# A change to a kernel

A Trainium2 kernel in raw Bass. Each change is traced through the code before it is run; then its result is given, and at the end why.

## The inputs

From the reference program:

~~~python
D_MODEL = 1024
BATCH = 1
SEQ = 256
DEPTH = 2
MEM_LEN = 256
HEAD_DIM = 128
A_HEADS = 8
B_HEADS = 8
A_WIDTH = A_HEADS * HEAD_DIM
B_WIDTH = B_HEADS * HEAD_DIM
EVEN_WIDTH = A_WIDTH + B_WIDTH
EVEN_IN = 3 * A_WIDTH + 3 * B_WIDTH + EVEN_WIDTH
C_WIDTH = D_MODEL
C_BLOCKS = 8
C_BLOCK_DIM = C_WIDTH // C_BLOCKS
CONV_WIDTH = 4
RG_C = 8.0
D_HEADS = 8
D_WIDTH = D_HEADS * HEAD_DIM
ODD_WIDTH = C_WIDTH + D_WIDTH
ODD_IN = C_WIDTH + 3 * D_WIDTH + ODD_WIDTH
HGRN_CHUNK = 32
RET_CHUNK = 64
MOBA_BLOCK = 256
MOBA_TOPK = 3
MOBA_QCHUNK = 16
ROPE_THETA = 500000.0
ROPE_DIM = HEAD_DIM // 4
RET_THETA = 10000.0
XA_HEADS = 4
XA_HEAD_DIM = 128
XA_WIDTH = XA_HEADS * XA_HEAD_DIM
N_EVEN = (DEPTH + 1) // 2
N_ODD = DEPTH // 2
EPS = 1e-6
kernel_name = 'hybrid_hgrn2_moba_rglru_retention'
~~~

The reference program's inputs, by name, type and shape:

~~~text
x: float32 [1, 256, 1024]
mem: float32 [1, 256, 1024]
positions: int32 [1, 256]
hgrn_lb_logits: float32 [3, 1024]
ev_norm: float32 [1, 1024]
ev_w_in: float32 [1, 1024, 8192]
ev_hgrn_gain: float32 [1, 1024]
ev_w_out: float32 [1, 2048, 1024]
od_norm: float32 [1, 1024]
od_w_in: float32 [1, 1024, 6144]
od_conv_w: float32 [1, 4, 1024]
od_conv_b: float32 [1, 1024]
od_rg_wa: float32 [1, 8, 128, 128]
od_rg_ba: float32 [1, 1024]
od_rg_wx: float32 [1, 8, 128, 128]
od_rg_bx: float32 [1, 1024]
od_rg_lambda: float32 [1, 1024]
od_ret_gain: float32 [1, 1024]
od_ret_bias: float32 [1, 1024]
od_w_out: float32 [1, 2048, 1024]
xa_norm: float32 [2, 1024]
xa_mem_norm: float32 [2, 1024]
xa_wq: float32 [2, 1024, 512]
xa_wkv: float32 [2, 1024, 1024]
xa_wo: float32 [2, 512, 1024]
final_norm: float32 [1024]
~~~

## The kernel

This version passes the check below. Parts that the changes do not touch are left out, as marked.

~~~python
from contextlib import ExitStack
import numpy as np
import concourse.bass as bass
from concourse import mybir
F32 = mybir.dt.float32
F32R = mybir.dt.float32r
I32 = mybir.dt.int32
ALU = mybir.AluOpType
ACT = mybir.ActivationFunctionType
AX_X = mybir.AxisListType.X
P = 128
S = 256
D = 1024
KC = D // P
# ... lines 15 to 22 left out
FAR = 1e6
ROUND = 1.5 * 2.0 ** 23
TWO_PI_A = 6.28125
# ... lines 26 to 34 stand in the diff
    N_ROWS += _rows
C_INV_RET, C_INV_MOBA, C_SIGN_RET, C_SIGN_MOBA, C_LOG_G, N_CONST = 0, 1, 2, 3, 4, 12
SLABS = []
# ... lines 38 to 62 left out
def hybrid_trunk(nc, I, out):
    with ExitStack() as ctx:
        def sb(name, shape, dt=F32):
            return ctx.enter_context(nc.sbuf_tensor(name, shape, dt))
        def sem(name):
            return ctx.enter_context(nc.semaphore(name))
# ... lines 69 to 73 left out
        y_hi = sb("y_hi", [P, 2 * KC, S], F32R)
        y_lo = sb("y_lo", [P, 2 * KC, S], F32R)
# ... lines 76 to 83 left out
        prm_rows = sb("prm_rows", [P, 2, P])
        prm = sb("prm", [P, N_ROWS])
        const = sb("const", [P, N_CONST])
        ident = sb("ident", [P, P])
# ... lines 88 to 96 left out
        dist = sb("dist", [P, 3 * P])
        dmask = sb("dmask", [P, 4, 3 * P])
# ... lines 99 to 101 left out
        st = sb("stats", [P, 64])
# ... lines 103 to 107 left out
        packed = dmask[:, :, :].rearrange("p h c -> p (h c)")[:, 0:4 * S].rearrange("p (w t) -> p w t", w=4)
# ... lines 109 to 111 left out
        square_hi = y_hi[:, 12:16, :].rearrange("p k t -> p (k t)")
        square_lo = y_lo[:, 12:16, :].rearrange("p k t -> p (k t)")
        kx = scan_mask[:, :].rearrange("p (h t) -> p h t", h=4)
        proj = [ctx.enter_context(nc.psum_tensor(f"proj{i}", [P, 512], F32)) for i in range(4)]
        head = [ctx.enter_context(nc.psum_tensor(f"head{i}", [P, 512], F32)) for i in range(4)]
# ... lines 117 to 122 left out
        bank_free = [sem(f"bank_free{i}") for i in range(4)]
        x_landed = [sem(f"x_landed{t}") for t in range(T)]
        a_squared = sem("a_squared")
        mem_landed = sem("mem_landed")
        gain_landed = sem("gain_landed")
        prm_landed = sem("prm_landed")
        pos_landed = sem("pos_landed")
        rg_landed = [sem(f"rg_landed{g}") for g in range(2)]
        fgain_landed = sem("fgain_landed")
        out_landed = sem("out_landed")
        masks_filled = sem("masks_filled")
        masks_ready = sem("masks_ready")
        prm_turned = sem("prm_turned")
        prm_ready = sem("prm_ready")
# ... lines 137 to 162 left out
        z_ready = sem("z_ready")
        v_ready = sem("v_ready")
# ... lines 165 to 170 stand in the diff
        b_ready = sem("b_ready")
        exps_ready = sem("exps_ready")
# ... lines 173 to 178 left out
        att_ready = sem("att_ready")
# ... lines 180 to 204 left out
        dmask_ready = sem("dmask_ready")
# ... lines 206 to 213 left out
        def blocks(i):
            return W[:, i, :].rearrange("p (h t) -> p h t", h=4)
        def pairs(i):
            return W[:, i, :].rearrange("p (h r c) -> p h r c", h=4, r=4)
        def param(name, k):
            c = PARAM_AT[name] + k
            return prm[:, c:c + 1]
# ... lines 221 to 252 left out
        def bank(n, u, half=0):
            return proj[2 * ((TURN[n] + half) % 2) + u]
# ... lines 255 to 262 left out
        def y_src(i):
            if i == 5:
                return late_row.rearrange("p (h t) -> p h t", h=4)
            return blocks((4, 4, 3, 3, 2, None, 2, 2)[i])
        def param_rows(eng, name, rows, landed):
            src = I[name]
            src = (src.rearrange("(k p) -> k p", p=P) if len(src.shape) == 1 else
                   src.rearrange("a (k p) -> (a k) p", p=P) if len(src.shape) == 2 else
                   src.rearrange("a b (k p) -> (a b k) p", p=P))
            r = PARAM_AT[name]
            t = r // P
            eng.dma_start(prm_rows[r - P * t:r - P * t + rows, t, :], src).then_inc(landed, 16)
        def turned_at(k):
            return head[k % 4][:, S * (k // 4):S * (k // 4) + S]
        def conv_out(g):
            if g:
                return v_sb[:, :, :].rearrange("p t c -> p (t c)").rearrange("p (h t) -> p h t", h=4)
            return blocks(2)
        block = ctx.enter_context(nc.Block())
        @block.sync
        def _(sp):
            for t in range(T):
                sp.dma_start(x_sb[:, t, :], I["x"][0][P * t:P * t + P, :]).then_inc(x_landed[t], 16)
            def first_quarter(q):
                sp.dma_start(raw_quarter(0, q), dram_slab(0)[:, :, P * q:P * q + P]).then_inc(first_landed[q], 16)
            first_quarter(0)
# ... lines 289 to 296 stand in the diff
                    sp.wait_ge(lo_ready, 4 * (n - 1))
                if n == slab("B", "z", 0):
                    sp.dma_start(mem_rows, I["mem"][0].rearrange("(t p) d -> p t d", p=P)).then_inc(mem_landed, 16)
                if n == slab("C", "x", 0):
                    for m, name in enumerate(("od_rg_wa", "od_rg_wx")):
                        for g in range(2):
                            sp.dma_start(rg_w[:, 2 * g + m], I[name][0][4 * g:4 * g + 4].rearrange(
                                "h i j -> i h j")).then_inc(rg_landed[g], 16)
                sp.dma_start(raw[:, n % 2, :].rearrange("p (k c) -> p k c", k=4 if SLABS[n][2] == "W" else KC),
                             dram_slab(n)).then_inc(w_landed[n % 2], 16)
            sp.wait_ge(turned, 4 * 5)
            sp.dma_start(fgain, I["final_norm"].rearrange("(a d) -> a d", a=1).broadcast_to([P, D])
                         ).then_inc(fgain_landed, 16)
            sp.wait_ge(fin_ready, 1)
            sp.dma_start(out[0][0:P, 512:1024], x_sb[:, 0, 512:1024]).then_inc(out_landed, 16)
            sp.wait_ge(fin_ready, 2)
            sp.dma_start(out[0][0:P, 0:512], x_sb[:, 0, 0:512]).then_inc(out_landed, 16)
            sp.wait_ge(fin_ready, 3)
            sp.dma_start(out[0][P:S, 512:1024], x_sb[:, 1, 512:1024]).then_inc(out_landed, 16)
            sp.wait_ge(out_landed, 16 * 4)
        @block.gpsimd
        def _(pool):
            pool.memset(ident[:], 0.0)
            pool.drain()
# ... lines 321 to 328 stand in the diff
            pool.wait_ge(masks_filled, 1)
            for c in (0, 2 * P):
# ... lines 331 to 334 left out
            pool.iota(dist[:, 0:S], pattern=[[1, S]], base=0, channel_multiplier=-1,
                      allow_small_or_imprecise_dtypes=True)
            pool.iota(dist[:, S:3 * P], pattern=[[1, P]], base=0, channel_multiplier=-1,
# ... lines 338 to 342 left out
            pool.affine_select(out=dist[:, 0:S], in_=dist[:, 0:S], compare_op=ALU.is_ge, fill=FAR, base=0,
                               pattern=[[1, S]], channel_multiplier=-1)
            pool.affine_select(out=dist[:, S:3 * P], in_=dist[:, S:3 * P], compare_op=ALU.is_ge, fill=FAR, base=0,
# ... lines 346 to 348 left out
            pool.tensor_copy(avg[:], zs[:, 0, 0:P])
            pool.memset(att[:], 0.0)
# ... lines 351 to 357 stand in the diff
                pool.wait_ge(exps_ready, 3 * g + 3)
                f = chunk_decay
# ... lines 360 to 366 left out
                pool.tensor_tensor(pairs(1)[:, :, 0:4:2, :], pairs(0)[:, :, 0:4:2, :],
                                   f[:, :, 1:8:4, :].broadcast_to([P, 4, 2, 64]), ALU.mult)
# ... lines 369 to 389 stand in the diff
                pool.wait_ge(x_added, 12 + 2 * t + c + 1)
                pool.tensor_tensor(W[:, 2 + t, 512 * c:512 * c + 512], x_sb[:, t, 512 * c:512 * c + 512],
# ... lines 392 to 397 left out
        def _(act):
            def ahead(n, q):
# ... lines 400 to 408 left out
                act.activation(ring_quarter(w_hi, n, q), raw_quarter(n, q), ACT.Copy).then_inc(hi_ready, 1)
            def square_half(i, src, c):
                if i > 1 and c == 0:
                    act.wait_ge(inv_ready, i - 1)
                for t in range(T):
                    act.drain()
                    last = act.activation(junk[:, 0:512], src[:, t, 512 * c:512 * c + 512], ACT.Square,
                                          accum_out=st[:, 2 * c + t:2 * c + t + 1])
                last.then_inc(sumsq, 1)
            def root(i):
                act.wait_ge(inv_ready, i)
                act.activation(st[:, 6:8], st[:, 4:6], ACT.Sqrt).then_inc(rstd_ready, 1)
            def xT_high(i, j0, gain, gk):
                for k in range(KC):
# ... lines 423 to 426 left out
                    act.activation(xT_hi[:, k, :], turned_at(k), ACT.Copy,
                                   scale=param(gain, gk + k)).then_inc(xT_hi_ready, 1)
            def mn_high(layer):
                for k in range(KC):
                    act.activation(y_hi[:, k, :], memT[:, k, :], ACT.Copy,
                                   scale=param("xa_mem_norm", KC * layer + k)).then_inc(mn_hi_ready, 1)
            def silu(n):
                i = {"A": 0, "B": 2, "C": 4, "D": 6}[SLABS[n][0]] + SLABS[n][3]
                filled(act, n, 1)
                if i:
                    act.wait_ge(y_ready, i)
# ... lines 438 to 442 left out
            def copy_bank(n, u, dst, s):
                filled(act, n, u)
                act.activation(dst, bank(n, u)[:], ACT.Copy).then_inc(s, 1)
# ... lines 446 to 449 left out
            def y_high(i):
                G = i % 4
                act.wait_ge(y_ready, i + 1)
                act.activation(y_hi[:, 4 * G:4 * G + 4, :], y_src(i), ACT.Copy).then_inc(y_hi_ready, 1)
            def half_row_squares(t):
# ... lines 455 to 457 left out
                act.activation(junk[:, 0:w], x_sb[:, t, 0:w], ACT.Square, accum_out=st[:, t:t + 1])
            def root_of_row(t):
                act.drain()
                act.wait_ge(half_ms, t + 1)
                act.activation(st[:, 4 + t:5 + t], st[:, t:t + 1], ACT.Sqrt, scale=1.0 / D,
                               bias=st[:, 62 + t:63 + t]).then_inc(row_root, 1)
            act.dma_start(prm_rows[0:KC, 0, :], I["ev_norm"].rearrange("a (k p) -> (a k) p", p=P)
# ... lines 465 to 469 left out
            act.wait_ge(prm_turned, 1)
            act.activation(prm[:, 0:KC], proj[2][:, 0:KC], ACT.Copy).then_inc(prm_ready, 1)
            root_of_row(1)
            act.wait_ge(first_landed[0], 16)
            act.activation(ring_quarter(w_hi, 0, 0)[:, 0:4, :], raw_quarter(0, 0)[:, 0:4, :], ACT.Copy).then_inc(first_hi, 1)
            act.drain()
            xT_high(0, 0, "ev_norm", 0)
            act.wait_ge(first_landed[1], 16)
            act.activation(ring_quarter(w_hi, 0, 1), raw_quarter(0, 1), ACT.Copy).then_inc(hi_ready, 2)
            ahead(-1, 3)
# ... lines 480 to 486 stand in the diff
            act.activation(soft[:, 2, :], soft[:, 1, :], ACT.Exp, scale=-1.0).then_inc(soft_exp, 1)
            def square_parts(u):
                act.activation(square_hi[:, 512 * u:512 * u + 512], head[u][:], ACT.Square)
                act.activation(W[:, 5, 512 * u:512 * u + 512], head[u][:], ACT.Square).then_inc(o_square, 1)
# ... lines 491 to 494 left out
            def rstd_a(g):
                for u in range(2):
                    act.wait_ge(ms_psum, 2 * g + u + 1)
                    act.activation(W[:, 5, 512 * u:512 * u + 512], head[2 + u][:], ACT.Ln, bias=st[:, 60:61])
                act.drain()
                act.activation(wview(5), wview(5), ACT.Exp, scale=-0.5).then_inc(o_rstd, 1)
# ... lines 501 to 504 left out
            def stage_a(g):
# ... lines 506 to 515 left out
                act.preload_act_table_set("natural_log_exp_and_others")
# ... lines 517 to 523 left out
                act.wait_ge(b_ready, g + 1)
                act.activation(wview(0), wview(2), ACT.Exp, scale=-1.0).then_inc(exps_ready, 1)
                act.activation(chunk_decay[:], chunk_sum[:], ACT.Exp).then_inc(exps_ready, 1)
# ... lines 527 to 532 stand in the diff
                ahead(q, 2)
                ahead(q, 3)
                ahead(z, 0)
# ... lines 536 to 542 left out
            def softmax_exp(i, h, moba):
                act.wait_ge(row_max, i)
                for t in range(T):
# ... lines 546 to 550 left out
                    src = pr if moba else head[h][:, 256 * t:256 * t + 256]
                    act.activation(pr, src, ACT.Exp, bias=st[:, 24 + c:25 + c], scale=SCALE,
                                   accum_out=st[:, 32 + c:33 + c]).then_inc(probs, 1)
            def turn_rows_packed(n, u, w, s):
# ... lines 555 to 557 left out
                for h in range(2):
                    a = 64 * u + 32 * h
                    act.activation(packed[a:a + 32, 2 * w, :], bank(n, u)[0:32, S * h:S * h + S], ACT.Copy)
                copy_bank(n, u, W[:, w, 512 * u:512 * u + 512], s)
            def stage_b(g):
# ... lines 563 to 569 left out
                if g:
                    y_high(2)
# ... lines 572 to 574 left out
                if g == 0:
                    act.preload_act_table_set("natural_log_exp_and_others")
# ... lines 577 to 594 left out
                if g:
                    for j in range(4):
                        act.wait_ge(turned, 4 + j + 1)
                        act.activation(memT[:, j:KC:4, :], head[j][:].rearrange("p (k t) -> p k t", k=2),
                                       ACT.Copy).then_inc(memT_ready, 1)
# ... lines 600 to 612 left out
            def cross_high(layer, u):
                act.wait_ge(o_psum, 8 + 2 * layer + (4 if layer else 0) + u + 1)
                act.activation(y_hi[:, KC + 2 * u:KC + 2 * u + 2, :], head[u][:].rearrange("p (h t) -> p h t", h=2),
                               ACT.Copy).then_inc(y_hi_ready, 1)
            def query(nq, h):
                act.wait_ge(quarter_used, 4 * nq + h + 1)
                act.activation(blocks(0)[:, h, :], bank(nq, h % 2, h // 2)[:, 0:S], ACT.Copy).then_inc(q_rows, 1)
# ... lines 620 to 651 left out
            def last_cross():
# ... lines 653 to 660 left out
                act.preload_act_table(ACT.Exp)
# ... lines 662 to 684 left out
            def out_stage(name, layer, i):
# ... lines 686 to 688 left out
                ahead(n, 1)
                if layer == 0:
# ... lines 691 to 696 stand in the diff
                    y_high(7)
                ahead(n, 3)
                ahead(n + 1, 0)
                if layer == 0:
                    y_high(3)
# ... lines 702 to 737 left out
            xT_high(2, 12, "od_norm", 0)
            def silu_of_c(g):
                silu(slab("C", "z", g))
            def gate(g, m):
                name, s = (("od_rg_ba", rgate_ready), ("od_rg_bx", igate_ready))[m]
                if g:
                    act.wait_ge(h_ready if m else root_used, g)
                for h in range(4):
                    if h % 2 == 0:
                        act.wait_ge(gates_psum, 4 * g + 2 * m + h // 2 + 1)
                    last = act.activation(blocks(3 + m)[:, h, :], head[2 * m + h // 2][:, S * (h % 2):S * (h % 2) + S],
                                          ACT.Sigmoid, bias=param(name, 4 * g + h))
                last.then_inc(s, 1)
            def decays(g):
                act.preload_act_table(ACT.Exp)
                act.drain()
                act.wait_ge(soft_ready, 1)
                for h in range(4):
                    act.activation(blocks(5)[:, h, :], blocks(3)[:, h, :], ACT.Exp,
                                   scale=soft[:, 7, 4 * g + h:4 * g + h + 1])
            def tanhs(g):
                act.drain()
                for h in range(4):
                    last = act.activation(blocks(3)[:, h, :], blocks(3)[:, h, :], ACT.Tanh,
                                          scale=soft[:, 6, 4 * g + h:4 * g + h + 1])
                last.then_inc(decay_ready, 1)
# ... lines 764 to 769 stand in the diff
                def rows(u):
                    filled(act, cx, u)
                    if g:
                        act.wait_ge(xf_ready, 2 * g)
                    act.activation(cxp[:, 2 * u:2 * u + 2, 3:S + 3], bank(cx, u)[:].rearrange("p (h t) -> p h t", h=2),
                                   ACT.Copy).then_inc(cx_ready, 1)
# ... lines 776 to 787 left out
                rows(0)
                ahead(cx, 3)
                rows(1)
# ... lines 791 to 796 stand in the diff
                    root_c(0)
                ahead(z, 3)
                gate(g, 0)
            def rstd_d(g):
                for u in range(2):
                    act.wait_ge(ms_psum, 4 + 2 * g + u + 1)
# ... lines 803 to 814 stand in the diff
                    last = act.activation(rope_tmp[a:a + 64, 2 * u:2 * u + 2, :],
                                          bank(n, u)[b:b + 64, :].rearrange("p (h t) -> p h t", h=2), ACT.Copy)
                last.then_inc(halves_swapped, 1)
            def stage_d(g):
# ... lines 819 to 827 left out
                else:
                    silu(slab("D", "z", 0))
# ... lines 830 to 837 stand in the diff
                    y_high(6)
                ahead(k, 1)
# ... lines 840 to 842 left out
                act.wait_ge(q_ready, 2 + 2 * g + 1)
                swap_halves(k, 0)
# ... lines 845 to 858 stand in the diff
                ahead(v, 3)
                ahead(z, 0)
                ahead(z, 1)
                ahead(z, 2)
                if g == 0:
                    y_high(5)
                ahead(z, 3)
                if g == 0:
                    act.wait_ge(h_ready, 2)
# ... lines 868 to 874 stand in the diff
            stage_d(1)
            out_stage("OUT1", 1, 4)
            last_cross()
            act.preload_act_table(ACT.Sqrt)
            def last_square(i, t, c0, width, acc):
                act.wait_ge(x_added, 12 + i)
                act.drain()
                act.activation(junk[:, 0:width], x_sb[:, t, c0:c0 + width], ACT.Square, scale=D ** -0.5,
                               accum_out=st[:, acc:acc + 1]).then_inc(last_sumsq, 1)
            def root_of_tile(t):
                act.wait_ge(early_ms, t + 1)
                act.drain()
                act.activation(st[:, 6 + t:7 + t], st[:, 2 + t:3 + t], ACT.Sqrt,
                               bias=st[:, 4 + t:5 + t]).then_inc(last_root, 1)
# ... lines 889 to 897 left out
            act.activation(x_sb[:, 1, 0:512], W[:, 3, 0:512], ACT.Copy, scale=st[:, 9:10]).then_inc(fin_act, 1)
# ... lines 899 to 901 left out
        def _(dve):
            def ahead(n, q):
# ... lines 904 to 907 left out
                dve.tensor_tensor(ring_quarter(w_lo, n, q), raw_quarter(n, q),
                                  ring_quarter(w_hi, n, q).bitcast(F32), ALU.subtract).then_inc(lo_ready, 1)
            def rstd(i, wait=True):
                dve.wait_ge(sumsq, 2 * (i + 1))
                dve.tensor_tensor(st[:, 4:6], st[:, 0:2], st[:, 2:4], ALU.add)
                dve.drain()
                dve.tensor_scalar(st[:, 4:6], st[:, 4:6], 1.0 / D, EPS, ALU.mult, ALU.add)
                dve.drain()
                dve.reciprocal(st[:, 4:6], st[:, 4:6]).then_inc(inv_ready, 1)
# ... lines 917 to 928 left out
            def xT_low(i, gain, gk):
                for k in range(KC):
                    dve.wait_ge(xT_hi_ready, KC * i + k + 1)
                    dve.scalar_tensor_tensor(out=xT_lo[:, k, :], in0=turned_at(k),
                                             scalar=param(gain, gk + k), in1=xT_hi[:, k, :].bitcast(F32),
                                             op0=ALU.mult, op1=ALU.subtract).then_inc(xT_lo_ready, 1)
            def mn_low(layer, use, ks):
                for k in ks:
                    dve.wait_ge(mn_hi_ready, KC * use + k + 1)
                    dve.scalar_tensor_tensor(out=y_lo[:, k, :], in0=memT[:, k, :],
                                             scalar=param("xa_mem_norm", KC * layer + k),
                                             in1=y_hi[:, k, :].bitcast(F32),
                                             op0=ALU.mult, op1=ALU.subtract).then_inc(mn_lo_ready, 1)
# ... lines 942 to 957 left out
            def half_row_mean(t):
                dve.wait_ge(x_landed[t], 16)
                w = 768 if t else 512
                dve.tensor_tensor_reduce(out=junk[:, w:1024], in0=x_sb[:, t, w:1024], in1=x_sb[:, t, w:1024],
                                         scale=1.0, scalar=0.0, op0=ALU.mult, op1=ALU.add, accum_out=st[:, 2 + t:3 + t])
# ... lines 963 to 972 left out
            dve.tensor_scalar(diag, ident[:], st[:, 6:7], None, ALU.mult).then_inc(diag_ready, 1)
# ... lines 974 to 982 left out
            dve.wait_ge(prm_ready, 1)
# ... lines 984 to 986 left out
            dve.tensor_tensor(ring_quarter(w_lo, 0, 1), raw_quarter(0, 1), ring_quarter(w_hi, 0, 1).bitcast(F32),
                              ALU.subtract).then_inc(lo_ready, 2)
            ahead(-1, 3)
            ahead(slab("A", "f", 0), 0)
            dve.wait_ge(prm_ready, 2)
# ... lines 992 to 1068 left out
            def square_low(i):
                for u in range(2):
                    sq = W[:, 5, 512 * u:512 * u + 512]
                    dve.wait_ge(o_square, 2 * i + u + 1)
                    dve.tensor_tensor(square_lo[:, 512 * u:512 * u + 512], sq, square_hi[:, 512 * u:512 * u + 512].bitcast(F32),
                                      ALU.subtract).then_inc(square_split, 1)
# ... lines 1075 to 1079 left out
            def gated_a(g):
# ... lines 1081 to 1087 left out
                dve.tensor_tensor(blocks(4), blocks(4), zs[:], ALU.mult).then_inc(y_ready, 1)
            def stage_a(g):
# ... lines 1090 to 1110 left out
                for h in range(4):
                    last = dve.tensor_tensor(b[:, h, 0:NCH:2, :], b[:, h, 0:NCH:2, :],
                                             chunk_sum[:, h, 0:NCH:2, :].broadcast_to([P, NCH // 2, HGRN_CHUNK]),
                                             ALU.subtract)
# ... lines 1115 to 1124 left out
                if g:
                    dve.wait_ge(y_lo_ready, g)
# ... lines 1127 to 1137 left out
                dve.tensor_tensor(pairs(2)[:, :, 2:4, :], pairs(4)[:, :, 2:4, :],
                                  half_decay[:, :, 2:4, :].broadcast_to([P, 4, 2, 64]), ALU.mult
# ... lines 1140 to 1145 stand in the diff
                    dve.wait_ge(masks_ready, 3)
                for h in range(4):
                    dve.wait_ge(att_psum, 4 * g + h + 1)
                    dve.copy_predicated(att[:, h, :], seen[:], head[h][:, 0:3 * P]).then_inc(att_ready, 1)
# ... lines 1150 to 1152 left out
            def rope_moba(w, ready, done, cnt, n, q):
# ... lines 1154 to 1162 left out
                for h in range(4):
                    a = 32 * h
                    last = dve.tensor_tensor(blocks(w)[0:32, h, :], x[a:a + 32, :], y[a:a + 32, :], ALU.add)
                last.then_inc(done, 1)
            def softmax_max(i, h, moba):
                dve.wait_ge(scores, i)
                if moba:
                    for t in range(T):
# ... lines 1171 to 1173 left out
                        dve.tensor_tensor_reduce(out=sc, in0=head[h][:, a:b], in1=causal[:, a:b], scale=1.0,
                                                 scalar=3 * NEG, op0=ALU.add, op1=ALU.max,
                                                 accum_out=st[:, 16 + c:17 + c])
                else:
                    dve.tensor_reduce(st[:, 16 + 2 * h:18 + 2 * h], head[h][:].rearrange("p (t k) -> p t k", t=2),
                                      AX_X, ALU.max)
                dve.drain()
                dve.tensor_scalar(st[:, 24 + 2 * h:26 + 2 * h], st[:, 16 + 2 * h:18 + 2 * h], -SCALE, None, ALU.mult
                                  ).then_inc(row_max, 2)
            def softmax_norm(i, h, moba):
                dve.wait_ge(probs, i)
                dve.reciprocal(st[:, 40 + 2 * h:42 + 2 * h], st[:, 32 + 2 * h:34 + 2 * h])
                dve.drain()
                for t in range(T):
# ... lines 1188 to 1190 left out
                    last = dve.tensor_scalar(pr, pr, st[:, c:c + 1], None, ALU.mult)
                last.then_inc(probs_norm, 1)
            def gated_b(g):
                dve.wait_ge(z_ready, 2 * (3 + g))
                for u in range(2):
                    dve.wait_ge(o_psum, 4 + 2 * g + u + 1)
                    last = dve.tensor_tensor(W[:, 3, 512 * u:512 * u + 512], head[u][:],
                                             zs[:, 2 * u:2 * u + 2, :].rearrange("p h t -> p (h t)"), ALU.mult)
                last.then_inc(y_ready, 1)
            def stage_b(g):
# ... lines 1201 to 1224 left out
                dve.wait_ge(y_lo_ready, 2 + g)
# ... lines 1226 to 1238 left out
            def cross_low(i, u):
                dve.wait_ge(y_hi_ready, i)
                dve.tensor_tensor(y_lo[:, KC + 2 * u:KC + 2 * u + 2, :], head[u][:].rearrange("p (h t) -> p h t", h=2),
                                  y_hi[:, KC + 2 * u:KC + 2 * u + 2, :].bitcast(F32), ALU.subtract
                                  ).then_inc(y_lo_ready, 1)
            def first_cross():
# ... lines 1245 to 1267 left out
                for u in range(2):
                    cross_low(4 + u + 1, u)
            def last_cross():
# ... lines 1271 to 1281 left out
                softmax_max(12 + 2, 1, False)
                ahead(nq, 2)
# ... lines 1284 to 1295 stand in the diff
                ahead(n, 1)
                if layer:
# ... lines 1298 to 1332 left out
            xT_low(2, "od_norm", 0)
            def conv(g, u):
                cxp = wview(0, 2)[:, 0:4 * (S + 3)].rearrange("p (h t) -> p h t", h=4)
                xf = conv_out(g)
                dve.wait_ge(cx_ready, 2 * g + u + 1)
                dve.drain()
                for h in (2 * u, 2 * u + 1):
                    dve.tensor_scalar(xf[:, h, :], cxp[:, h, 0:S], param("od_conv_w", 4 * g + h),
                                      param("od_conv_b", 4 * g + h), ALU.mult, ALU.add)
                for j in range(1, 4):
                    dve.drain()
                    for h in (2 * u, 2 * u + 1):
                        last = dve.scalar_tensor_tensor(out=xf[:, h, :], in0=cxp[:, h, j:j + S],
                                                        scalar=param("od_conv_w", KC * j + 4 * g + h),
                                                        in1=xf[:, h, :], op0=ALU.mult, op1=ALU.add)
                last.then_inc(xf_ready, 1)
            def one_minus_a2(g):
                dve.wait_ge(a_squared, g + 1)
# ... lines 1351 to 1353 left out
            def gated_c(g):
# ... lines 1355 to 1361 left out
                dve.tensor_tensor(row, row, zs[:].rearrange("p h t -> p (h t)"), ALU.mult).then_inc(y_ready, 1)
# ... lines 1363 to 1381 left out
            def rope_full(n, u, w, done, i):
                dve.wait_ge(halves_swapped, i)
                src = bank(n, u)[:].rearrange("p (h t) -> p h t", h=2)
                dst = blocks(w)[:, 2 * u:2 * u + 2, :]
# ... lines 1386 to 1390 left out
            def gated_d(g):
                dve.wait_ge(o_rstd, 3 + g)
                if g:
                    dve.wait_ge(y_lo_ready, 9)
                for h in range(4):
                    dve.scalar_tensor_tensor(out=blocks(2)[:, h, :], in0=head[h // 2][:, S * (h % 2):S * (h % 2) + S],
                                             scalar=param("od_ret_gain", 4 * g + h), in1=blocks(4)[:, h, :],
# ... lines 1398 to 1400 left out
                for h in range(4):
                    last = dve.scalar_tensor_tensor(out=blocks(2)[:, h, :], in0=blocks(2)[:, h, :],
                                                    scalar=param("od_ret_bias", 4 * g + h), in1=zs[:, h, :],
                                                    op0=ALU.add, op1=ALU.mult)
                last.then_inc(y_ready, 1)
            def decayed(g, hs):
                for h in hs:
                    i = 4 * g + h
                    dve.wait_ge(dmask_ready, i + 1)
                    dve.wait_ge(att_psum, 8 + i + 1)
                    dve.tensor_tensor(att[:, h, :], head[h][:, 0:384], dmask[:, h, :], ALU.mult).then_inc(att_ready, 1)
# ... lines 1412 to 1420 left out
            def stage_d(g):
                q, k, v, z = (slab("D", c, g) for c in "qkvz")
                ahead(q, 0)
                ahead(q, 1)
                if g:
# ... lines 1426 to 1431 stand in the diff
                rope_full(q, 1, 0, q_ready, 4 * g + 2)
                ahead(k, 2)
# ... lines 1434 to 1459 left out
            def factor(t):
                dve.wait_ge(last_root, t + 1)
                dve.reciprocal(st[:, 8 + t:9 + t], st[:, 6 + t:7 + t]).then_inc(last_rstd, 1)
            def scaled(t, c):
                dve.tensor_scalar(x_sb[:, t, 512 * c:512 * c + 512], W[:, 2 + t, 512 * c:512 * c + 512],
                                  st[:, 8 + t:9 + t], None, ALU.mult).then_inc(fin_ready, 1)
# ... lines 1466 to 1474 left out
            dve.tensor_scalar(st[:, 4:5], st[:, 0:1], EPS, None, ALU.add).then_inc(early_ms, 1)
# ... lines 1476 to 1480 left out
            add_last(5, 1, 768, head[2][:, 0:256])
# ... lines 1482 to 1485 left out
            dve.tensor_scalar(st[:, 5:6], st[:, 1:2], st[:, 10:11], EPS, ALU.add, ALU.add).then_inc(early_ms, 1)
# ... lines 1487 to 1492 left out
        def _(pe):
# ... lines 1494 to 1571 left out
            def warm_up(n):
                for _ in range(n):
                    pe.matmul(proj[3][:, 0:P], ident[:], ident[:], start=True, stop=True)
# ... lines 1575 to 1577 left out
            pe.transpose(proj[2][:, 0:KC], prm_rows[0:KC, 0, :], ident[0:KC, 0:KC]).then_inc(prm_turned, 1)
# ... lines 1579 to 1582 left out
            def second_tile_turned(b):
                pe.wait_ge(row_normed, b // 2 + 1)
                for k in (b, b + 4):
                    last = pe.transpose(turned_at(k)[:, P:S], mem_rows[:, 1, P * k:P * k + P], ident[:])
# ... lines 1587 to 1621 left out
                    last = pe.matmul(dst, wl[:, k, :], xT_hi[:, k, :], start=False, stop=(k == KC - 1))
                last.then_inc(quarter_used, 1)
            def first_slab(n):
# ... lines 1625 to 1636 stand in the diff
                    last = values_out(h, [(0, 0, S, att[:, h, 0:S]), (1, P, P, att[:, h, S:3 * P])])
                    if h % 2:
                        last.then_inc(o_psum, 1)
            def mean_square(u):
                pe.matmul(head[2 + u][:], avg[:], square_hi[:, 512 * u:512 * u + 512], start=True, stop=False)
                pe.matmul(head[2 + u][:], avg[:], square_lo[:, 512 * u:512 * u + 512], start=False, stop=True
# ... lines 1643 to 1647 left out
            def stage_a(g):
# ... lines 1649 to 1653 left out
                    slab_t(i)
                    slab_f(q)
# ... lines 1656 to 1667 stand in the diff
                        pe.matmul(head[h][:, S * t:S * t + P], W[:, 0, c:c + P], W[:, 4, c:c + P],
                                  start=True, stop=True)
# ... lines 1670 to 1672 left out
                for h in range(4):
                    for t in range(T):
                        pe.matmul(head[h][0:64, S * t + 64:S * t + P], pairs(1)[:, h, 2 * t, :],
                                  pairs(1)[:, h, 2 * t + 1, :], start=True, stop=True)
                for h in range(4):
                    c = S * h
                    pe.matmul(head[h][:, P:S], W[:, 2, c:c + P], W[:, 2, c + P:c + S], start=True, stop=True
# ... lines 1680 to 1682 left out
                pe.wait_ge(att_ready, 4 * g + 4)
                out_a(g)
            def values_out(h, spans):
                dst = head[h // 2][:, S * (h % 2):S * (h % 2) + S]
# ... lines 1687 to 1690 left out
            def turn_probs_b(g):
                for h in range(4):
                    pe.wait_ge(probs_norm, 4 * g + h + 1)
                    for c in range(3):
                        last = pe.transpose(head[h][:, P * c:P * c + P],
                                            wview(2, 2)[:, 384 * h + P * c:384 * h + P * c + P], ident[:])
# ... lines 1697 to 1705 left out
            def stage_b(g):
# ... lines 1707 to 1713 left out
                else:
# ... lines 1715 to 1721 left out
                    pe.wait_ge(y_ready, 3)
# ... lines 1723 to 1729 left out
                pe.wait_ge(y_ready, 2 + g)
# ... lines 1731 to 1736 left out
            def out_proj(name, layer):
                n = slab(name, (0, 0))
                done = 4 if layer == 0 else 10
                pe.wait_ge(y_lo_ready, done - 2)
# ... lines 1741 to 1751 left out
                pe.wait_ge(y_lo_ready, done)
# ... lines 1753 to 1776 left out
            def first_cross():
# ... lines 1778 to 1797 left out
                for q in range(4):
                    if q < 2:
                        pe.wait_ge(y_lo_ready, 5 + q)
                    quarter_t(no, q, y_hi, y_lo, KC + 2 * (q % 2), half=q // 2)
            def last_cross():
# ... lines 1803 to 1828 left out
                pe.wait_ge(y_lo_ready, 11)
# ... lines 1830 to 1836 left out
                pe.wait_ge(y_lo_ready, 12)
# ... lines 1838 to 1871 left out
            def stage_d(g):
# ... lines 1873 to 1881 left out
                pe.wait_ge(y_ready, 5 if g == 0 else 7)
# ... lines 1883 to 1890 left out
                pe.wait_ge(att_ready, 8 + 4 * g + 4)
# ... lines 1892 to 1932 left out
~~~

## The check

Each version is built for the chip and then run in the instruction-level simulator with its race detector on. The run must end, and the outputs must be finite and agree with the reference within bounds. A version can fail by a data race, a semaphore race, a deadlock, NaN or inf, wrong values, a read of memory that it has not written, or a refusal by the build. The simulator fills memory that was never written with NaN and refuses most reads of bytes that still belong to an earlier tile.

## Change 1, to the kernel above

~~~diff
--- before.py
+++ after.py
@@ -26,9 +26,10 @@
 TWO_PI_B = float(np.float32(round((2 * np.pi - TWO_PI_A) * 2.0 ** 20) / 2.0 ** 20))
 TWO_PI_C = float(2 * np.pi - TWO_PI_A - TWO_PI_B)
 PI_IN = 3.1415925
-PARAM_ROWS = [("ev_norm", 8), ("hgrn_lb_logits", 24), ("ev_hgrn_gain", 8), ("od_norm", 8), ("od_conv_w", 32),
-              ("od_conv_b", 8), ("od_rg_ba", 8), ("od_rg_bx", 8), ("od_rg_lambda", 8), ("od_ret_gain", 8),
+PARAM_ROWS = [("ev_norm", 8), ("hgrn_lb_logits", 24), ("od_rg_lambda", 8), ("ev_hgrn_gain", 8), ("od_norm", 8),
+              ("od_conv_w", 32), ("od_conv_b", 8), ("od_rg_ba", 8), ("od_rg_bx", 8), ("od_ret_gain", 8),
               ("od_ret_bias", 8), ("xa_norm", 16), ("xa_mem_norm", 16)]
+N_EARLY = 40
 PARAM_AT, N_ROWS = {}, 0
 for _name, _rows in PARAM_ROWS:
     PARAM_AT[_name] = N_ROWS
@@ -165,6 +166,7 @@
         y_ready = sem("y_ready")
         y_hi_ready = sem("y_hi_ready")
         y_lo_ready = sem("y_lo_ready")
+        conv_hi_ready = sem("conv_hi_ready")
         f_sig = sem("f_sig")
         f_ready = sem("f_ready")
         lnf_ready = sem("lnf_ready")
@@ -289,8 +291,12 @@
             first_quarter(1)
             sp.dma_start(raw[:, 0, :].rearrange("p (k c) -> p k c", k=KC)[:, :, 2 * P:4 * P],
                          dram_slab(0)[:, :, 2 * P:4 * P]).then_inc(first_landed[2], 16)
+            for name, rows in PARAM_ROWS[1:3]:
+                param_rows(sp, name, rows, prm_landed)
             for n in range(1, NSLAB):
                 if n == 2:
+                    for name, rows in PARAM_ROWS[3:]:
+                        param_rows(sp, name, rows, prm_landed)
                     sp.dma_start(const[:], I["shape_constants"]).then_inc(pos_landed, 16)
                     sp.dma_start(memT[:, 0, :].bitcast(I32), I["positions"].broadcast_to([P, S])).then_inc(pos_landed, 16)
                 if n >= 2:
@@ -321,8 +327,6 @@
             pool.affine_select(out=ident[:], in_=ident[:], compare_op=ALU.not_equal, fill=1.0, base=0,
                                pattern=[[-1, P]], channel_multiplier=1)
             pool.drain().then_inc(masks_ready, 1)
-            for name, rows in PARAM_ROWS[1:]:
-                param_rows(pool, name, rows, prm_landed)
             pool.wait_ge(first_hi, 2)
             pool.tensor_tensor(ring_quarter(w_lo, 0, 0), raw_quarter(0, 0), ring_quarter(w_hi, 0, 0).bitcast(F32),
                                ALU.subtract).then_inc(first_lo, 1)
@@ -351,7 +355,7 @@
             pool.drain().then_inc(masks_ready, 1)
             def y_low(i):
                 G = i % 4
-                pool.wait_ge(y_hi_ready, i + 1 + 2 * (i >= 4))
+                pool.wait_ge(y_hi_ready, i + 1 + (i >= 4))
                 pool.tensor_tensor(y_lo[:, 4 * G:4 * G + 4, :], y_src(i), y_hi[:, 4 * G:4 * G + 4, :].bitcast(F32),
                                    ALU.subtract).then_inc(y_lo_ready, 1)
             def keys_carried(g):
@@ -369,21 +373,26 @@
                 pool.tensor_tensor(pairs(2)[:, :, 0:2, :], pairs(0)[:, :, 0:2, :],
                                    half_decay[:, :, 0:2, :].broadcast_to([P, 4, 2, 64]), ALU.mult
                                    ).then_inc(k_carried, 1)
-            def rg_products(g):
+            def gated_input(g):
                 pool.wait_ge(igate_ready, g + 1)
-                xf = conv_out(g)
-                pool.tensor_tensor(blocks(4), blocks(4), xf, ALU.mult)
+                pool.tensor_tensor(blocks(4), blocks(4), conv_out(g), ALU.mult)
+            def decay_square(g):
                 pool.wait_ge(decay_ready, g + 1)
                 pool.drain()
-                pool.tensor_tensor(xf, blocks(5), blocks(5), ALU.mult).then_inc(a_squared, 1)
+                pool.tensor_tensor(conv_out(g), blocks(5), blocks(5), ALU.mult).then_inc(a_squared, 1)
+            def conv_high():
+                pool.wait_ge(y_ready, 5)
+                pool.tensor_copy(y_hi[:, 0:4, :], y_src(4)).then_inc(conv_hi_ready, 1)
             keys_carried(0)
             y_low(0)
             keys_carried(1)
             for i in range(1, 4):
                 y_low(i)
-            rg_products(0)
-            y_low(4)
-            rg_products(1)
+            gated_input(0)
+            decay_square(0)
+            gated_input(1)
+            conv_high()
+            decay_square(1)
             for i in range(5, 8):
                 y_low(i)
             def last_gain(t, c):
@@ -480,7 +489,7 @@
             ahead(slab("A", "f", 0), 0)
             act.preload_act_table(ACT.Exp)
             act.wait_ge(prm_turned, 2)
-            act.activation(prm[:, KC:], proj[2][:, KC:N_ROWS], ACT.Copy).then_inc(prm_ready, 1)
+            act.activation(prm[:, KC:N_EARLY], proj[2][:, KC:N_EARLY], ACT.Copy).then_inc(prm_ready, 1)
             act.wait_ge(lb_max, 1)
             act.activation(lbp[:, 0:3, :], lbp[:, 0:3, :], ACT.Exp).then_inc(lb_exp, 1)
             act.wait_ge(soft_abs, 1)
@@ -527,6 +536,9 @@
                 act.activation(wview(3), wview(2), ACT.Exp).then_inc(exps_ready, 1)
                 ahead(q, 0)
                 v_rows(i)
+                if g == 0:
+                    act.wait_ge(prm_turned, 3)
+                    act.activation(prm[:, N_EARLY:], head[0][:, N_EARLY:N_ROWS], ACT.Copy).then_inc(prm_ready, 1)
                 ahead(q, 1)
                 if g:
                     y_high(0)
@@ -691,6 +703,7 @@
                     for h in range(4):
                         turned_probs(4 + h + 1, h, 384)
                 else:
+                    act.preload_act_table_set("natural_log_exp_and_others")
                     rstd_d(1)
                 ahead(n, 2)
                 if layer:
@@ -764,6 +777,12 @@
             def root_c(g):
                 act.wait_ge(one_minus, g + 1)
                 act.activation(wview(3), wview(3), ACT.Sqrt).then_inc(root_ready, 1)
+            def dm(g, h):
+                i = 4 * g + h
+                if g:
+                    act.wait_ge(att_ready, 8 + i - 3)
+                act.activation(dmask[:, h, :], dist[:], ACT.Exp, scale=const[:, C_LOG_G + i:C_LOG_G + i + 1],
+                               bias=st[:, 61:62]).then_inc(dmask_ready, 1)
             def stage_c(g):
                 cx, z = slab("C", "x", g), slab("C", "z", g)
                 cxp = wview(0, 2)[:, 0:4 * (S + 3)].rearrange("p (h t) -> p h t", h=4)
@@ -791,6 +810,9 @@
                 if g:
                     tanhs(0)
                 ahead(z, 0)
+                if g:
+                    for h in range(4):
+                        dm(0, h)
                 ahead(z, 1)
                 ahead(z, 2)
                 if g:
@@ -803,12 +825,6 @@
                     act.activation(W[:, 4, 512 * u:512 * u + 512], head[2 + u][:], ACT.Ln, bias=st[:, 60:61])
                 act.drain()
                 act.activation(wview(4), wview(4), ACT.Exp, scale=-0.5).then_inc(o_rstd, 1)
-            def dm(g, h):
-                i = 4 * g + h
-                if g:
-                    act.wait_ge(att_ready, 8 + i - 3)
-                act.activation(dmask[:, h, :], dist[:], ACT.Exp, scale=const[:, C_LOG_G + i:C_LOG_G + i + 1],
-                               bias=st[:, 61:62]).then_inc(dmask_ready, 1)
             def swap_halves(n, u):
                 filled(act, n, u)
                 for a, b in ((0, 64), (64, 0)):
@@ -830,8 +846,6 @@
                 ahead(q, 2)
                 swap_halves(q, 0)
                 ahead(q, 3)
-                if g == 0:
-                    y_high(4)
                 ahead(k, 0)
                 swap_halves(q, 1)
                 if g:
@@ -845,14 +859,16 @@
                 if g == 0:
                     tanhs(1)
                 ahead(k, 3)
-                dm(g, 0)
-                dm(g, 1)
+                if g:
+                    dm(1, 0)
+                    dm(1, 1)
                 ahead(v, 0)
                 act.wait_ge(q_ready, 2 + 2 * g + 2)
                 swap_halves(k, 1)
                 ahead(v, 1)
-                dm(g, 2)
-                dm(g, 3)
+                if g:
+                    dm(1, 2)
+                    dm(1, 3)
                 ahead(v, 2)
                 if g == 0:
                     root_c(1)
@@ -868,7 +884,8 @@
                 for u in range(2):
                     act.wait_ge(o_psum, 10 + 2 * g + u + 1)
                     square_parts(u)
-                act.preload_act_table_set("natural_log_exp_and_others")
+                if g == 0:
+                    act.preload_act_table_set("natural_log_exp_and_others")
             stage_c(0)
             stage_c(1)
             stage_d(0)
@@ -1140,6 +1157,7 @@
                                   ).then_inc(q_carried, 1)
                 ahead(z, 0)
                 if g == 0:
+                    dve.wait_ge(prm_ready, 3)
                     angles()
                 ahead(z, 1)
                 if g == 0:
@@ -1284,12 +1302,12 @@
                 softmax_max(12 + 3, 2, False)
                 softmax_norm(24 + 4, 1, False)
                 softmax_norm(24 + 6, 2, False)
-                cross_low(11, 0)
+                cross_low(10, 0)
                 softmax_max(12 + 4, 3, False)
                 ahead(nq, 3)
                 softmax_norm(24 + 8, 3, False)
                 ahead(no, 0)
-                cross_low(12, 1)
+                cross_low(11, 1)
             def out_stage(name, layer, use):
                 n = slab(name, (0, 0))
                 ahead(n, 0)
@@ -1426,6 +1444,10 @@
                     gated_d(0)
                 ahead(q, 2)
                 rope_full(q, 0, 0, q_ready, 4 * g + 1)
+                if g == 0:
+                    dve.wait_ge(conv_hi_ready, 1)
+                    dve.tensor_tensor(y_lo[:, 0:4, :], y_src(4), y_hi[:, 0:4, :].bitcast(F32), ALU.subtract
+                                      ).then_inc(y_lo_ready, 1)
                 ahead(q, 3)
                 ahead(k, 0)
                 ahead(k, 1)
@@ -1625,12 +1647,16 @@
                 first_quarter_products(n)
                 second_quarter_products(n)
                 pe.wait_ge(prm_ready, 1)
-                pe.wait_ge(prm_landed, 16 * (len(PARAM_ROWS) - 1))
-                pe.transpose(proj[2][:, 0:P], prm_rows[:, 0, :], ident[:])
-                pe.transpose(proj[2][:, P:N_ROWS], prm_rows[0:N_ROWS - P, 1, :], ident[0:N_ROWS - P, 0:N_ROWS - P]
+                pe.wait_ge(prm_landed, 16 * 2)
+                pe.transpose(proj[2][:, 0:N_EARLY], prm_rows[0:N_EARLY, 0, :], ident[0:N_EARLY, 0:N_EARLY]
                              ).then_inc(prm_turned, 1)
                 slab_f(n, [2, 3])
                 pe.wait_ge(prm_ready, 2)
+            def late_params():
+                pe.wait_ge(prm_landed, 16 * (len(PARAM_ROWS) - 1))
+                pe.transpose(head[0][:, 0:P], prm_rows[:, 0, :], ident[:])
+                pe.transpose(head[0][:, P:N_ROWS], prm_rows[0:N_ROWS - P, 1, :], ident[0:N_ROWS - P, 0:N_ROWS - P]
+                             ).then_inc(prm_turned, 1)
             def out_a(g):
                 for h in range(4):
                     pe.wait_ge(att_ready, 4 * g + h + 1)
@@ -1656,12 +1682,15 @@
                 else:
                     first_slab(f)
                     slab_t(i)
+                    late_params()
                     slab_f(q)
                 slab_f(z, [0])
                 pe.wait_ge(kinv_ready, g + 1)
                 pe.wait_ge(qdec_ready, 2 * g + 2)
                 if g:
                     pe.wait_ge(y_ready, g)
+                else:
+                    pe.wait_ge(prm_ready, 3)
                 for h in range(4):
                     for t in range(T):
                         c = S * h + P * t
~~~

### Trace

1. The diff, hunk by hunk.
- PARAM_ROWS: `od_rg_lambda` moves to rows 32..39; `N_EARLY = 40`.
- New semaphore `conv_hi_ready`.
- SP: issues `PARAM_ROWS[1:3]` before the slab loop and `PARAM_ROWS[3:]` at n == 2, all on `prm_landed`; writes `prm_rows`.
- Pool: its parameter DMAs are removed.
- `y_low`: the wait offset drops from 2 to 1 for i >= 4.
- `rg_products` is split; `conv_high` writes `y_hi[:, 0:4]`; the order of Pool work changes.
- ACT: `prm` is copied as [8:40] from `proj[2]`, then [40:160] from `head[0]` in `stage_a(0)`.
- ACT: table preload added in `out_stage`; `dm(0, h)` moves into `stage_c(1)`; `y_high(4)` is removed; the preload at the end of `stage_d` becomes g == 0 only.
- DVE: `prm_ready` 3 before `angles()`; `cross_low` arguments 10 and 11; `y_lo[:, 0:4]` now written by DVE.
- PE: waits for `prm_landed` 32, transposes 40 rows; `late_params` transposes all 160 rows into `head[0]`; waits for `prm_ready` 3.

2. Row layout. ev_norm takes 0..7, logits 8..31, lambda 32..39, gain 40..47, od_norm 48..55, conv_w 56..87, conv_b 88..95, ba 96..103, bx 104..111, ret_gain 112..119, ret_bias 120..127, xa_norm 128..143, xa_mem_norm 144..159. No entry crosses row 128, so `param_rows` slices stay inside one `t`. `N_ROWS` is still 160. The name count is 13, so `len(PARAM_ROWS) - 1` = 12 DMAs, and the full count is 192.

3. Does the early wait `pe.wait_ge(prm_landed, 16 * 2)` name two particular DMAs? SP issues in this order: logits +16, lambda +16; then n = 1: slab 1 into `raw[:, 1, :]`; then n = 2: ten `param_rows(sp, name, rows, prm_landed)`, each +16. The first wait in the loop is `sp.wait_ge(lo_ready, 4 * (n - 1))`, under `if n >= 2:`, and it stands after the ten. The hunk ranges cover old lines 289 to 296 and the next printed line is that wait, so no hidden line sits between. At n = 1 there is no wait at all. All twelve DMAs can therefore be in flight together.

4. Can SP queue order save it? The Trainium skill's DMA page says completion is not FIFO per issuing engine, and that two DMAs in flight on one semaphore can fill each other's counts. Logits has 24 rows (its DRAM side lists 24 rows of 128), so by the k rule it splits over 12 engines; lambda and the 8-row tensors use 8; the 16-row ones use 16. On HWDGE the sequencer posts the remaining 16 − k at once: 4 for logits, 8 for lambda, 8 for gain, od_norm and so on. Logits and lambda give 12 with no data landed; gain, od_norm and one more 8-row tensor add 24 more. Issued early enough, 36 >= 32 is reached before any parameter row has arrived.

5. Does PE reach the wait only after something that orders the late ten behind the early two? Before it stand the first two quarters' products and `prm_ready` 1. Those depend on `first_landed`, `x_landed` and ACT's ev_norm DMA, none of which is an increment by the logits or lambda DMA. SP does not wait on anything from PE before the ten. So the value 32 can be met by increments of different DMAs, and nothing separates them. In the old code the only wait printed on this semaphore was for the full 12 × 16, which is unambiguous; the code elsewhere gives `first_landed[q]` one semaphore per separately awaited SP DMA.

6. Consequence of a wrong match: `pe.transpose(proj[2][:, 0:N_EARLY], prm_rows[0:N_EARLY, 0, :], ...)` can read rows 8..39 while they are still being written. That is an unordered DMA write and PE read, rooted in the same ambiguous wait. The late ten write partitions 40..127 and slot 1, disjoint from the transposed rows, so they do not collide by bytes.

7. `late_params` waits for 192, the total. It reads all 160 rows after all have landed. `head[0][:, 0:160]` is 640 bytes, inside one bank. ACT waits `prm_turned` 3, copies [40:160] and raises `prm_ready` to 3; PE waits for 3 before writing the `head` scores. ACT's copy comes after `v_rows(i)` and PE's transpose after `slab_t(i)`, so neither waits on the other in a circle.

8. Are parameters needed before `prm_ready` 3? The lower-bound logits and lambda lie under 40 and are covered by `prm_ready` 2. `ev_hgrn_gain` is used in gated_a, after the DVE wait for 3 in stage A. The left-out DVE body between cannot be inspected further.

9. `y_hi_ready` counts. `y_high` 0..3 give 4, first cross gives 6, then `y_high(5)` 7, (6) 8, (7) 9, last cross 10 and 11. `y_low(5)` waits 5 + 1 + 1 = 7, `y_low(7)` waits 9; `cross_low(10, 0)` and `(11, 1)` match. ACT's `cross_high` itself waits only on `o_psum`.

10. `y_lo_ready` now has DVE writing the seventh increment while Pool writes the fifth-to-seventh blocks'. OUT1 waits for 8, then 10. Could 8 be met without the DVE part? `y_low(6)` needs `y_high(6)`, which needs `y_ready` 7, from `gated_d(0)` on DVE in `stage_d(1)`, after the DVE split in `stage_d(0)`. The count of 8 therefore means blocks 4 and 5.

11. `conv_high` waits `y_ready` 5 and copies `y_src(4)` = `blocks(2)` into an F32R SBUF buffer, legal for Pool. Its former reader `y_high(4)` had the same `y_ready` wait. `decay_square(1)` writes `conv_out(1)`, which is `v_sb`, not `blocks(2)`. DVE waits `conv_hi_ready` before the subtraction. Earlier PE reads of `y_hi[:, 0:4]` for the memory projections are in left-out lines.

12. `dm(0, h)` now runs in `stage_c(1)`, when `packed` (an alias of `dmask`) was last used in stage B; `dist` and `const` are long ready. Its `dmask_ready` increments are still 1..4, and `dm(1, h)` gives 5..8.

13. Weighing. The counts in steps 7, 9, 10 and 12 are consistent. The fault is the partial wait of step 3: 32 on a semaphore that twelve unordered SP DMAs raise. It lies at the very start of the kernel and holds for the program as written on every schedule, whereas the stale read of step 6 depends on timing. The forecast is that the race detector reports a semaphore race on `prm_landed`.

Verdict before the run: it fails with a semaphore race (chance of passing: 10 in 100).

### Result

The version failed with a semaphore race.

~~~text
SemaphoreRace: PE (I-2596) waits for semaphore $118 prm_landed >= 32, which can be met by SP (I-57) (incremented it to 16), SP (I-58) (incremented it to 32) and also by SP (I-68) (incremented it to 176), SP (I-69) (incremented it to 192): on hardware the wait may pass after either.
~~~

## Trying a fix

Step 3 found this: PE's wait for `prm_landed >= 32` is meant for SP I-57 and I-58, but unordered late transfers such as I-68 and I-69, at 176 and 192, can supply its counts. The early pair needs its own semaphore; `late_params` then counts the other ten.

~~~diff
--- before.py
+++ after.py
@@ -128,4 +128,5 @@
         gain_landed = sem("gain_landed")
         prm_landed = sem("prm_landed")
+        early_prm_landed = sem("early_prm_landed")
         pos_landed = sem("pos_landed")
         rg_landed = [sem(f"rg_landed{g}") for g in range(2)]
@@ -293,5 +294,5 @@
                          dram_slab(0)[:, :, 2 * P:4 * P]).then_inc(first_landed[2], 16)
             for name, rows in PARAM_ROWS[1:3]:
-                param_rows(sp, name, rows, prm_landed)
+                param_rows(sp, name, rows, early_prm_landed)
             for n in range(1, NSLAB):
                 if n == 2:
@@ -1648,5 +1649,5 @@
                 second_quarter_products(n)
                 pe.wait_ge(prm_ready, 1)
-                pe.wait_ge(prm_landed, 16 * 2)
+                pe.wait_ge(early_prm_landed, 16 * 2)
                 pe.transpose(proj[2][:, 0:N_EARLY], prm_rows[0:N_EARLY, 0, :], ident[0:N_EARLY, 0:N_EARLY]
                              ).then_inc(prm_turned, 1)
@@ -1654,5 +1655,5 @@
                 pe.wait_ge(prm_ready, 2)
             def late_params():
-                pe.wait_ge(prm_landed, 16 * (len(PARAM_ROWS) - 1))
+                pe.wait_ge(prm_landed, 16 * (len(PARAM_ROWS) - 3))
                 pe.transpose(head[0][:, 0:P], prm_rows[:, 0, :], ident[:])
                 pe.transpose(head[0][:, P:N_ROWS], prm_rows[0:N_ROWS - P, 1, :], ident[0:N_ROWS - P, 0:N_ROWS - P]
~~~

Each wait now asks for the full total of its semaphore: 32 from two transfers and 160 from ten. PE has passed the early wait before `late_params`, so its 160-row transpose is covered for both groups. A left-out waiter for 192 on `prm_landed` would deadlock, though that is unlikely. The larger risk is a fault hidden by this one, such as the earlier write of `y_hi[:, 0:4]` by Pool or the use of `head[0]`. Chance of passing: 77 in 100.

The patched version passed the check.

The run confirms that the message is gone and that nothing else fails in the simulator; the patched version was not run on a chip. The patch cures the fault and keeps the early and late split, at the price of one semaphore. An SP wait for the early pair before the late ten would also serve, but would hold back SP's later loads. The waiter for 192 was a guess at left-out lines, and no deadlock followed.

## Why change 1 failed

The deciding rule comes from the message and the Trainium skill's DMA page: a wait on a partial count is unsafe when later DMAs that raise the same semaphore can be in flight and are not ordered after that wait or after the increments that it counts, because completion is not FIFO per issuing engine. Before the change PE waited for the full total of all the parameter loads, so no increment could stand in for another.

A chip could be harmed: by the same page the sequencer posts part of the count of a DMA that uses fewer than 16 engines before its data lands, so the early transpose could read stale or unwritten rows.

The trace in hindsight. The forecast was right. Steps 3 to 5 decided it, and they hold; the arithmetic of step 4 holds on recount. Step 5 rests partly on left-out lines before the wait, step 8 on the unseen DVE body, step 11 on unseen PE reads of `y_hi`, and step 12 on the unseen end of `packed`. The result confirms the ambiguous wait. The run of the patched version raised no fault over the counts of steps 7, 9 and 10 or the moves of steps 11 and 12, in the simulator only. The unordered read of step 6 has the same root, and the patched version orders it.

To carry over. When a change splits one group of DMA loads into an early and a late part, check that every increment a wait does not count is ordered after that wait, or after the increments that it counts. If neither holds, give the early part its own semaphore, or issue the later loads only after the early ones have completed or the waiter has passed.
